# A change to a kernel

A Trainium2 kernel in Tile. Each change is traced through the code before it is run; then its result is given, and at the end why.

## The inputs

From the reference program:

~~~python
D_MODEL = 1024
BATCH = 1
SEQ = 512
DEPTH = 1
CHUNK = 64
D_PLE = 256
D_FF = 2816
D_CONV = 512
CONV_WIDTH = 31
N_HEADS_GLA = 4
D_GLA_K = 256
D_GLA_V = 512
HEAD_K = D_GLA_K // N_HEADS_GLA
HEAD_V = D_GLA_V // N_HEADS_GLA
GATE_RANK = 16
GATE_TAU = 16.0
D_MIX = D_CONV + D_GLA_V
D_IN = 2 * D_CONV + 2 * D_GLA_K + 2 * D_GLA_V + GATE_RANK
EPS = 1e-6
SPLIT_POINTS = (
    D_CONV,
    2 * D_CONV,
    2 * D_CONV + D_GLA_K,
    2 * D_CONV + 2 * D_GLA_K,
    2 * D_CONV + 2 * D_GLA_K + D_GLA_V,
    2 * D_CONV + 2 * D_GLA_K + 2 * D_GLA_V,
)
kernel_name = "hymba_conformer_gla_macaron_block"
_drawn_inputs = setup_inputs
def setup_inputs(seed: int = 0) -> dict:
    key = jax.random.key(seed)
    ks = jax.random.split(key, 24)
    f32 = jnp.float32
    def w(k, shape, fan_in):
        return jax.random.normal(k, shape, f32) * (fan_in ** -0.5)
    def gain(k, shape):
        return 1.0 + 0.05 * jax.random.normal(k, shape, f32)
    def bias(k, shape, scale=0.02):
        return scale * jax.random.normal(k, shape, f32)
    return {
        "x": jax.random.normal(ks[0], (BATCH, SEQ, D_MODEL), f32),
        "p": jax.random.normal(ks[1], (DEPTH, BATCH, SEQ, D_PLE), f32),
        "ffn1_norm": gain(ks[2], (DEPTH, D_MODEL)),
        "ffn1_w_in": w(ks[3], (DEPTH, D_MODEL, 2 * D_FF), D_MODEL),
        "ffn1_w_out": w(ks[4], (DEPTH, D_FF, D_MODEL), D_FF),
        "mix_norm": gain(ks[5], (DEPTH, D_MODEL)),
        "w_in": w(ks[6], (DEPTH, D_MODEL, D_IN), D_MODEL),
        "conv_w": w(ks[7], (DEPTH, CONV_WIDTH, D_CONV), CONV_WIDTH),
        "conv_b": bias(ks[8], (DEPTH, D_CONV)),
        "conv_ln_g": gain(ks[9], (DEPTH, D_CONV)),
        "conv_ln_b": bias(ks[10], (DEPTH, D_CONV)),
        "gate_w_up": w(ks[11], (DEPTH, GATE_RANK, D_GLA_K), GATE_RANK),
        "gate_b": bias(ks[12], (DEPTH, D_GLA_K), 0.1),
        "gla_norm": gain(ks[13], (DEPTH, D_GLA_V)),
        "w_out": w(ks[14], (DEPTH, D_MIX, D_MODEL), D_MIX),
        "ffn2_norm": gain(ks[15], (DEPTH, D_MODEL)),
        "ffn2_w_in": w(ks[16], (DEPTH, D_MODEL, 2 * D_FF), D_MODEL),
        "ffn2_w_out": w(ks[17], (DEPTH, D_FF, D_MODEL), D_FF),
        "ple_norm": gain(ks[18], (DEPTH, D_MODEL)),
        "ple_w_gate": w(ks[19], (DEPTH, D_MODEL, D_MODEL), D_MODEL),
        "ple_w_proj": w(ks[20], (DEPTH, D_PLE, D_MODEL), D_PLE),
        "final_norm": gain(ks[21], (D_MODEL,)),
    }
def setup_inputs(seed=0):
    import zlib
    import numpy as np
    out = dict(_drawn_inputs(seed))
    spreads = {}
    factors = {'conv_b': 4.328,
     'conv_ln_g': 2.813,
     'conv_ln_b': 7.918,
     'gate_b': 4.252,
     'gla_norm': 3.4,
     'ffn2_norm': 3.552,
     'ple_norm': 7.471}
    for name, (base, spread) in spreads.items():
        noise = np.random.default_rng([zlib.crc32(name.encode()), seed]).standard_normal(out[name].shape)
        drawn = base * np.exp(spread * noise) if base else spread * noise
        out[name] = __import__('jax').numpy.asarray(drawn.astype(out[name].dtype))
    for name, factor in factors.items():
        out[name] = (out[name] * factor).astype(out[name].dtype)
    return out
~~~

## The kernel

This version passes the check below. Parts that the changes do not touch are left out, as marked.

~~~python
from contextlib import ExitStack
import concourse.bass as bass
import concourse.tile as tile
from concourse import mybir
from concourse.masks import make_identity
from concourse._compat import with_exitstack
F32 = mybir.dt.float32
F32R = mybir.dt.float32r
I32 = mybir.dt.int32
AF = mybir.ActivationFunctionType
ALU = mybir.AluOpType
PSUM = bass.MemoryType.PSUM
P = 128
SEQ = 512
# ... lines 15 to 22 left out
CH = 64
NCH = SEQ // CH
TB = SEQ // P
# ... lines 26 to 28 left out
HALF = SEQ // 2
CUTS = ((0, 4), (4, 8), (8, 12), (12, 16), (16, 22))
class Ordered:
    def __init__(self, tc, engine):
        self.tc, self.engine, self.on, self.last, self.latest = tc, engine, False, None, None
    def __getattr__(self, name):
        call = getattr(self.engine, name)
        def run(*args, **kwargs):
            inst = call(*args, **kwargs)
            if self.on:
                if self.last is not None:
                    self.behind(inst, self.last)
                self.last = inst
# ... lines 42 to 44 left out
    def behind(self, inst, first):
        self.tc.add_manual_dep(inst.ins, first.ins.name,
# ... lines 47 to 49 left out
def block_kernel(ctx: ExitStack, tc: tile.TileContext, a: dict, out: bass.AP):
    nc = tc.nc
    pe, dve, act, pool = (Ordered(tc, e) for e in (nc.tensor, nc.vector, nc.scalar, nc.gpsimd))
    def in_order(on):
        for e in (pe, dve, act):
            e.on, e.last = on, None
    cp = ctx.enter_context(tc.tile_pool(name="const", bufs=1))
# ... lines 57 to 63 stand in the diff
        return f"{s}_{uid[0]}"
    NA = 20
    NCV = 4
    other = {}
    whole_of = {}
    def bt2(dt=F32R, s="a"):
        t = big.tile([P, 2, SEQ], dt, tag="A", bufs=NA, name=nm(s))
        hi, lo = t[:, 0], t[:, 1]
        whole_of[id(hi)] = hi, t
        return hi, lo
    def bt(dt=F32, s="a"):
        if dt not in other:
            t, other[dt] = bt2(dt, s)
            return t
        return other.pop(dt)
    def cvt(dt=F32, s="cv"):
# ... lines 80 to 104 stand in the diff
    make_identity(nc, ident)
    ones = cp.tile([P, 1], F32, name="ones")
    pool.memset(ones, 1.0)
# ... lines 108 to 111 left out
    nrow = sum(n for _, n in vecs) - 8
    vcols = {}
    def columns(names, n, tile_name, queue):
        row = cp.tile([n, P], F32, name=tile_name + "r")
        col = cp.tile([P, n], F32, name=tile_name)
        r0 = 0
        for name, m in names:
            queue.dma_start(out=row[r0:r0 + m, :], in_=a[name][0].rearrange("(r p) -> r p", p=P))
# ... lines 120 to 122 left out
        def turn():
            ps = aux()
            pe.transpose(ps[:, 0:n], row, ident[:n, :n])
# ... lines 126 to 130 left out
    act.copy(warm, ones)
# ... lines 132 to 134 left out
        for _ in range(zeroed):
            pe.matmul(idle[:, 0:P], zeros, zeros, start=True, stop=True)
        for _ in range(n):
# ... lines 138 to 141 left out
        hi, lo = bt2(s=s) if alloc is bt else (alloc(F32R, s + "H"), alloc(F32R, s + "L"))
# ... lines 143 to 149 left out
        hi, lo = bt2(s=s)
# ... lines 151 to 153 left out
        hi, lo = bt2(s=s)
        act.activation(hi, src, AF.Copy, scale=g)
# ... lines 156 to 159 left out
        return wp.tile([P, 1024], F32, tag="raw", bufs=6, name=nm("wr"))[:, :nk * ncol].rearrange(
            "p (k c) -> p k c", k=nk)
# ... lines 162 to 169 left out
        hi = wp.tile([P, 1024], F32R, tag="wh", bufs=6, name=nm("wh"))
        lo = wp.tile([P, 1024], F32R, tag="wl", bufs=6, name=nm("wl"))
# ... lines 172 to 187 left out
        pe.matmul(ps, wh, xh, start=first, stop=False)
        pe.matmul(ps, wh, xl, start=False, stop=False)
        pe.matmul(ps, wl, xh, start=False, stop=last)
# ... lines 191 to 199 left out
    def rows_of(w, k):
        part, kk = (w[k // 4], k % 4) if isinstance(w, list) else (w, k)
        return part[0][:, kk, :], part[1][:, kk, :]
    def zblock(w, x, mid={}):
        ps = bank()
        for k in range(DC):
            if k in mid:
                mid[k]()
            wh, wl = rows_of(w, k)
            mm3(ps, wh, wl, *x[k], k == 0, k == DC - 1)
        return ps
    def rsqrt_mean(ss, n, w, bufs=3, between=None):
# ... lines 212 to 224 left out
    def spread(col, copy=True):
        ps = aux()
        for j in range(TB):
            pe.transpose(ps[:, j * P:(j + 1) * P], col[:, j:j + 1].to_broadcast([P, P]), ident)
        if not copy:
            return ps
        bc = tmp("bc", bufs=1)
        act.copy(bc, ps)
        return bc
    def colsum(srcs):
        ps = aux()
# ... lines 236 to 243 left out
        t = tmp("cs", 16)[:, :TB]
# ... lines 245 to 247 left out
    class Norm:
        def __init__(self, engine=dve):
            self.engine = engine
            self.acc = bt(s="sqacc")
            self.n = 0
        def add(self, h):
# ... lines 254 to 260 stand in the diff
        def rows(self):
            return rsqrt_mean(colsum([self.acc]), D, TB)
# ... lines 263 to 269 stand in the diff
                end = last and k == ks[-1] and i == 1
                pe.matmul(o, wh[:, k - k0, cs], xh, start=(first and k == ks[0] and i == 0), stop=False, skip_group_check=True)
                pe.matmul(o, wh[:, k - k0, cs], xl, start=False, stop=False, skip_group_check=True)
                pe.matmul(o, wl[:, k - k0, cs], xh, start=False, stop=end, skip_group_check=True)
# ... lines 274 to 285 stand in the diff
    class Right:
        def __init__(self, rows, gname):
            self.rows, self.gname = rows, gname
            self.raw, self.op = {}, {}
# ... lines 290 to 296 stand in the diff
                for jj in range(2):
                    c = 4 * k + 2 * jp + jj
                    act.activation(t[:, jj], hT[c][:, half * HALF:(half + 1) * HALF], AF.Copy, scale=vec(self.gname, c))
        def sums1(self, jp):
            b11, b12 = self.raw[0, 0, jp], self.raw[0, 1, jp]
            sub(b11, b12, b11)
        def sums2(self, jp):
            t1, b12 = self.raw[0, 0, jp], self.raw[0, 1, jp]
            b21, b22 = self.raw[1, 0, jp], self.raw[1, 1, jp]
            sub(b12, b22, b12)
            sub(b22, b22, t1)
            sub(b21, b21, b22)
        def split(self, *names):
            for name in names:
                op = self.op[name] = []
                for jp in range(2):
# ... lines 313 to 332 stand in the diff
            return [go(lambda: self.pieces(0, 0)),
                    go(lambda: self.pieces(1, 0), lambda: self.sums1(0)),
                    go(lambda: self.pieces(0, 1), lambda: self.sums2(0)),
                    go(lambda: self.pieces(1, 1), lambda: self.sums1(1)),
                    go(lambda: self.sums2(1))]
    class Left:
# ... lines 339 to 347 left out
        def tile(self):
            return wp.tile([P, 1024], F32, tag="sm", bufs=2, name=nm("sm")).rearrange("p (k c) -> p k c", k=4)
        def part(self, name, engine=None):
            if name not in self.done:
                self.done[name] = low(self.cut.pop(name, None) or high(getattr(self, name)), engine or dve)
            return self.done[name]
# ... lines 354 to 359 left out
        def s12(self):
            if hasattr(self, "s1"):
                return
            self.s1, self.s2 = self.tile(), self.tile()
# ... lines 364 to 370 left out
        def s4_(self):
            if hasattr(self, "s4"):
                return
            self.s4 = self.a12
            self.sum(self.s4, self.a12, self.s2)
    ffn1_in = a["ffn1_w_in"][0]
    hT = [big.tile([P, SEQ], F32, tag="H", bufs=DC, name=nm("h")) for _ in range(DC)]
    hg, xps, xt, squares = [], [], {}, []
    def load_x(c, n, times=1):
        nt = TB // n
        for h in range(n):
            tile_ = bt(s="x").rearrange("p (t c) -> p t c", t=nt)
            for i in range(times):
                t0, t1 = i * nt // times, (i + 1) * nt // times
                nc.sync.dma_start(out=tile_[:, t0:t1],
                                  in_=a["x"][0, (h * nt + t0) * P:(h * nt + t1) * P, c * P:(c + n) * P]
                                  .rearrange("(t p) c -> p t c", p=P))
            squares.append((tile_, h * nt, nt))
            for i in range(n):
                xt.setdefault(c + i, []).extend(tile_[:, t, i * P:(i + 1) * P] for t in range(nt))
    def turn_x(c, between=None):
        ps = bank()
# ... lines 393 to 399 left out
    def keep_x(c):
        (act.copy if c % 2 else dve.tensor_copy)(hT[c], xps[c])
    ssx = tmp("ssx", 32, bufs=1)
# ... lines 403 to 409 stand in the diff
        dve.tensor_reduce(out=sums[-1][:, t0:t0 + nt], in_=sq, axis=mybir.AxisListType.X, op=ALU.add)
    wraw, wpart = [raw(2, 4 * P) for _ in range(4)], []
    def load_w(k, n, queue=None):
        for i, c0 in enumerate((0, DFF)):
# ... lines 414 to 416 left out
    def split_w(k, n, copy=act.copy, cols=1):
        if k % 2 == 0:
            wpart.append([wp.tile([P, 1024], F32R, tag=t, bufs=6, name=nm(t)).rearrange("p (k c) -> p k c", k=2)
                          for t in ("wh", "wl")])
        hi, lo = (t[:, k % 2:k % 2 + n] for t in wpart[-1])
        src = wraw[k // 2][:, k % 2:k % 2 + n]
        for i in range(cols):
            cs = slice(i * 4 * P // cols, (i + 1) * 4 * P // cols)
            copy(hi[:, :, cs], src[:, :, cs])
        dve.tensor_tensor(out=lo, in0=src, in1=hi.bitcast(F32), op=ALU.subtract)
    def take(k, between):
        wh, wl = (t[:, k % 2] for t in wpart[k // 2])
        xh, xl = hg[k]
        for i, (w, x) in enumerate(((wh, xh), (wl, xh), (wh, xl))):
            for b in (0, 2, 1, 3):
                c0 = (b // 2 + 2 * (b % 2)) * P
                pe.matmul(ps0[b], w[:, c0:c0 + P], x, start=(k == i == 0), stop=(k == DC - 1 and i == 2))
# ... lines 434 to 446 left out
    w1.fetch("a11", "a12")
    made = [columns(vecs[1:], nrow, "vcol", nc.sync), bt(s="cwrow")[0:WIDTH, :],
            bt(s="gwurow")[:, 0:2 * P]]
    nc.sync.dma_start(out=made[1], in_=a["conv_w"][0])
    for i in range(P // RANK):
# ... lines 452 to 458 stand in the diff
    def rows_x():
        ss = tmp("cs", 16)[:, :TB]
        dve.tensor_reduce(out=ss, in_=ssx[:, 0:4 * len(sums)].rearrange("p (i t) -> p t i", t=TB),
                          axis=mybir.AxisListType.X, op=ALU.add)
        mid.append(rsqrt_mean(ss, D, TB, between=lambda: w1.part("a11")))
    for c in range(DC):
        nxt = {0: (1,), 1: (2, 3), 3: (4, 5), 5: (6, 7)}.get(c, ())
# ... lines 466 to 468 left out
        elif c in (3, 5):
# ... lines 470 to 473 left out
        for i in {1: (0, 1), 2: (2,), 3: (3, 4), 4: (5,), 5: (6, 7)}.get(c, ()):
            square_x(i)
        if c == 6:
            rows_x()
            w1.part("a12")
# ... lines 479 to 482 left out
    def constants():
        _, cwrow, gwurow = made
        gwu = cp.tile([P, 2 * P], F32, name="gwu")
        act.copy(gwu, gwurow)
        cw = cp.tile([P, 4 * WIDTH], F32, name="cw")
        ps = aux()
# ... lines 489 to 493 left out
        m1, m2 = (bt(s="m1")[:, 0:4 * CH].rearrange("p (c t) -> p c t", t=CH) for _ in range(2))
# ... lines 495 to 502 left out
        pool.tensor_copy(mask[CH:P], m2[CH:P])
# ... lines 504 to 508 left out
    def drive(units):
        todo = [[] for _ in units]
        for i, (before, _) in enumerate(units):
# ... lines 512 to 514 left out
        for jobs, (_, run) in zip(todo, units):
            for *_, f in sorted(jobs, key=lambda j: (-j[0], j[1])):
# ... lines 517 to 525 left out
    def ffn(w_in, w_out, x, gname, given, first, rsb, hooks, plain, far={}, casts={}, adds=()):
        norm = Norm()
        nhg = []
        got = {}
        npair = DFF // (2 * P)
        start = 1 + len(plain)
# ... lines 532 to 537 stand in the diff
            o = tmp(name)
            dve.tensor_tensor(out=two(o), in0=two(src), in1=row(i), op=ALU.mult)
            return o
        def silu(g):
            s = tmp("s")
            act.activation(s, g, AF.Silu)
# ... lines 544 to 554 stand in the diff
            o = tmp(name)
            dve.tensor_tensor(out=o, in0=ps, in1=got['rsb'], op=ALU.mult)
            return o
        def gated_block(p, s, u, i):
# ... lines 559 to 566 stand in the diff
            if not hasattr(p, "m"):
                p.m = tmp("m", 2 * SEQ, bufs=1).rearrange("p (f c) -> p f c", f=2)
            dve.tensor_tensor(out=p.m[:, :, i * HALF:(i + 1) * HALF], in0=two(u), in1=two(s), op=ALU.mult)
        def act_parts(p):
            c = [c for c, (f0, f1) in enumerate(CUTS) if f0 <= p.f < f1][0]
# ... lines 572 to 583 stand in the diff
                after["m7" if plain else "m5", start] = [gate0] if plain else [lambda: pairs[start + 1].cast("s1", "s3"), gate0]
# ... lines 585 to 604 stand in the diff
            return [lambda: gated(p, s, p.u, 1)]
        def plain_unit(j):
            up, i, k = j // 4, j // 2 % 2, j % 2
            def run(p):
# ... lines 609 to 615 stand in the diff
                for c in range(4):
                    mm3(ps, wh[:, c, cs], wl[:, c, cs], *x.rows[4 * k + c], k == c == 0, k == 1 and c == 3)
                if not k:
                    return []
                if not up:
                    def gate():
                        p.s[i] = silu(scaled(ps, "g1"))
                    return [gate]
                last = [lambda: gated_block(p, p.s[i], scaled(ps, "u1"), i),
                        lambda: act_parts(p) if i else None]
                if i and p is pairs[start - 1]:
                    after["m6", start] = last
                    return []
                return last
            return run
        USES = {"m1": ("a11", m1), "m2": ("a12", m2), "m6": ("s2", m6), "m7": ("s3", m7), "m5": ("s1", m5),
                "m4": ("a22", m4), "m3": ("s4", m3)}
        def unit(kind, i):
            p = pairs[i]
            def go(run):
                left = run(p)
                for f in after.pop((kind, i), ()):
                    f()
                hooks.get((kind, i), lambda *_: None)()
                return left
            if kind[0] == "h":
                j = int(kind[1])
                part, run = (f"a{1 + j // 4}{1 + j % 2}", plain_unit(j)) if j % 4 < 2 else (None, plain_unit(j))
                before = [(9, lambda: p.fetch(part))] if part else []
            else:
                part, run = USES[kind]
                before = []
            if kind in ("m1", "m2"):
                before.append((7, lambda: p.fetch(part)))
            elif kind == "m6":
                before += [(9, lambda: p.fetch("a21", "a22")), (6, p.s12)]
            elif kind in ("m7", "m3"):
                before.append((6, p.s3_ if kind == "m7" else p.s4_))
            if (kind, i) in casts:
                before.append((casts[kind, i], lambda: p.cast(part)))
            if part:
                make = p.add_part if (kind, i) in adds else p.part
                before.append((far.get((kind, i), AHEAD + (kind == "m5")), lambda: make(part)))
            return before, lambda: go(run)
        def second(cut):
            f0, f1 = cut
            last = f1 == CUTS[-1][1]
            kn = f1 - f0
            nk = kn // 2 if last else kn
            ps = {}
            def piece(n, g, begin, final, key=None):
                def get():
                    got[f0, n, g] = load(w_out, f0 + g * nk, nk, n * P, 2 * P)
                def make():
                    got[f0, n, g] = parts(got[f0, n, g])
                def run():
                    left = []
# ... lines 673 to 679 stand in the diff
                            f = f0 + k
                            mm3(ps[n + i], wh[:, kk, cs], wl[:, kk, cs], *pairs[f // 2].acts[f % 2],
                                k == 0, k == kn - 1)
                        if final:
# ... lines 684 to 686 left out
                            if last:
# ... lines 688 to 690 left out
                    if key:
                        hooks.get(key, lambda *_: None)()
# ... lines 693 to 700 left out
                    for h, *_ in left:
                        norm.add(h)
                return [(7, get), (AHEAD, make)], run
            if not last:
                return [piece(n, 0, True, True, ("g2", f0) if n == 0 else None) for n in range(0, DC, 2)]
            return ([piece(n, 0, True, False, ("last", n)) for n in range(0, 6, 2)],
                    [piece(n, 1, False, True, ("rest", n)) for n in range(0, 6, 2)]
                    + [piece(6, 0, True, False, ("rest", 6)), piece(6, 1, False, True, ("rest", 7))])
        units, had = [], set()
        def add(kind, i):
            if 0 <= i < npair and (kind, i) not in had:
                had.add((kind, i))
                units.append(unit(kind, i))
# ... lines 714 to 720 left out
                    due = due[1:]
            if i in cut_of:
                due += second(cut_of[i])
# ... lines 724 to 738 stand in the diff
            units += due[1:2]
            due = due[2:]
            if i in cut_of and i < end:
                due += second(cut_of[i])
        units += half[1:] + rest
        p0 = pairs[0]
        def first_out(norm_of_rows):
            got["rsb"] = norm_of_rows
            for i in range(2):
                s = silu(scaled(first[i][0], "g1"))
                gated_block(p0, s, scaled(first[i][1], "u1"), i)
        late = callable(rsb)
        if not late:
            first_out(rsb)
        opening = ("h0", 1) if plain else ("m1", 1)
# ... lines 754 to 760 stand in the diff
    def sums_hooks(x, names, at):
        h = {}
        for name, key in zip(names, at):
            h[key] = lambda *_, name=name: x.split(name)
        return h
    hooks = sums_hooks(xb, ("t2", "t3", "t1", "t4"), (("h4", 1), ("h5", 1), ("h7", 1), ("m1", 2)))
    w2 = Left(ffn1_in, 4)
    hooks.update({("h0", 1): steps[2], ("h1", 1): steps[3],
                  ("h4", 1): lambda *_: [steps[4](), xb.split("t2")],
                  ("h5", 1): lambda *_: [xb.split("t3"), w2.s12()]})
    hooks.update({("m5", 3): lambda *_: made[0](), ("m5", 4): lambda *_: constants(),
                  ("m4", 10): lambda *_: w_ahead.append(ahead(w_in, D_CONV, 2 * P)),
                  ("last", 4): lambda *_: w_ahead.append(ahead(w_in, 0, 2 * P))})
    FAR = {("h5", 1): 3, ("m1", 2): 3}
    CASTS = {("h5", 1): 4, ("m1", 2): 4}
    ADDS = {("h4", 1), ("m2", 2)}
    hg, norm = ffn(ffn1_in, a["ffn1_w_out"][0], xb, "mix_norm", {0: Left(ffn1_in, 0), 1: w1, 2: w2},
                   (ps0[:2], ps0[2:]), lambda: spread(mid[0]), hooks, (1,), FAR, CASTS, ADDS)
    pool.on = False
# ... lines 780 to 785 left out
    glu, acc, conv = [], [cvt() for _ in range(4)], []
# ... lines 787 to 797 left out
        for _ in range(n):
# ... lines 799 to 851 left out
    ps = bank()
# ... lines 853 to 869 left out
        ps = bank()
        pe.matmul(ps, gwu[:, j * P:(j + 1) * P], glr, start=True, stop=True)
        ab, mn = bt(s="ab"), bt(s="mn")
        act.activation(ab, ps, AF.Abs, bias=vec("gate_b", j))
        act.activation(mn, ps, AF.Relu, bias=nbias[:, j:j + 1], scale=-1.0)
# ... lines 875 to 910 left out
    def end_decay(j):
        ed = bt(s="ed")
        for c in range(NCH):
            cs = slice(c * CH, (c + 1) * CH)
# ... lines 915 to 953 left out
    def tokblock(w, t, mid={}):
        ps = bank()
        ts = slice(t * P, (t + 1) * P)
        i = 0
        for k in range(DC):
            wh, wl = w[k // 2][:2]
            xh, xl = hg[k]
# ... lines 961 to 967 left out
    def scores(j, between):
# ... lines 969 to 974 left out
        for u, (kk, qq) in enumerate(((kneg[j], qdec[j]), (kpos[j], qneg[j]))):
            for c in range(0, NCH, 2):
                for i in range(2):
                    d = slice(i * HK, (i + 1) * HK)
                    for cc in (c, c + 1):
                        s0 = (cc % 2) * CH
                        cs = slice(cc * CH, (cc + 1) * CH)
                        pe.matmul(p4s[i][s0:s0 + CH, u, c // 2, :], kk[d, cs], qq[d, cs], start=True, stop=True)
        hs = [slice(i * CH, (i + 1) * CH) for i in range(2)]
# ... lines 984 to 1002 left out
    def state(j, c):
        st = states[j]
        s4 = st[-1][1] if c % 4 else bt(s="st")
        s = s4[:, (c % 4) * HV:(c % 4 + 1) * HV]
# ... lines 1007 to 1012 left out
        st.append((s, s4))
    ops = []
    so = tmp("so", 16, bufs=1)
# ... lines 1016 to 1018 left out
    def outputs(t2):
        ops.extend([bank(), bank()])
        for t in (2 * t2, 2 * t2 + 1):
            for h in range(4):
                pe.matmul(out_of(t, h), sc[h][:, t, :], vt[t][:, h * HV:(h + 1) * HV],
                          start=(t % 2 == 0 and h < 2), stop=False, skip_group_check=True)
        for t in (2 * t2, 2 * t2 + 1):
            for j in range(2):
                for i in range(2):
                    c = 2 * t + i
                    for h in (2 * j, 2 * j + 1) if c else ():
                        d = slice((h % 2) * HK, (h % 2 + 1) * HK)
# ... lines 1031 to 1037 stand in the diff
    def chain(cs):
        for c in cs:
            for j in range(2):
                state(j, c)
    vt, kdt, wr = [], [], []
    for t in range(TB):
        ps = tokblock(wv, t, {5: lambda: chunk_sums(range(6)),
                             8: lambda: wr.append(high(raw_r[2])),
                             14: lambda: wr.append(high(raw_r[3]))} if t == 3 else {})
# ... lines 1047 to 1050 left out
        elif t == 1:
            taps(4)
        elif t == 2:
# ... lines 1054 to 1061 left out
        act.activation(v, ps, AF.Copy, scale=rs2[:, t:t + 1])
# ... lines 1063 to 1080 left out
    half = [None] * 8
    def part(ps, w, ks, first, last, mid={}):
        for k in ks:
            if k in mid:
                mid[k]()
            (wh, wl), (xh, xl) = rows_of(w, k), mix[k]
            pe.matmul(ps, wh, xh, start=(first and k == ks[0]), stop=False)
            pe.matmul(ps, wl, xh, start=False, stop=False)
            pe.matmul(ps, wh, xl, start=False, stop=(last and k == ks[-1]))
    def first_part(n, w, mid={}):
        ps = bank()
        part(ps, w, range(4, 8), True, False, mid)
        half[n] = (w, ps)
# ... lines 1094 to 1114 left out
        act.activation(r, ps, AF.Silu, scale=rs[:, t:t + 1])
# ... lines 1116 to 1153 left out
        for _ in steps:
# ... lines 1155 to 1168 left out
    for c in range(4):
        dve.tensor_tensor(out=acc[c], in0=acc[c], in1=mub, op=ALU.subtract)
        sq = bt(s="lnsq")
# ... lines 1172 to 1198 left out
    def wout_h(n, ps):
        h = hT[n]
        dve.tensor_tensor(out=h, in0=ps, in1=h, op=ALU.add)
        g, (hi, lo) = vec("ffn2_norm", n), bt2(s="hg")
        act.activation(hi, h, AF.Copy, scale=g)
        sq = norm.acc if n == 0 else bt(s="sq")
# ... lines 1205 to 1216 left out
    w0.part("a12")
    for k in range(4):
        for n in range(3):
            w, ps = half[n]
            wh, wl = rows_of(w, k)
            pe.matmul(ps, wh, mix[k][0], start=False, stop=False)
            pe.matmul(ps, wl, mix[k][0], start=False, stop=False)
        for n in range(3):
            pe.matmul(half[n][1], rows_of(half[n][0], k)[0], mix[k][1], start=False, stop=(k == 3))
    pT = []
    def turn_p(k):
        ps = aux()
        for t in range(TB):
            pe.transpose(ps[:, t * P:(t + 1) * P], ptok[t][:, k * P:(k + 1) * P], ident)
        hi, lo = bt2(s="pT")
        act.copy(hi, ps)
        dve.tensor_tensor(out=lo, in0=ps, in1=hi.bitcast(F32), op=ALU.subtract)
        pT.append((hi, lo))
    for n in range(7):
        if n > 2:
            part(half[n][1], half[n][0], range(0, 4), False, True)
        wout_h(n, half[n][1])
# ... lines 1239 to 1241 left out
    part(half[7][1], half[7][0], range(0, 4), False, True)
    wout_h(7, half[7][1])
    flush()
# ... lines 1245 to 1253 stand in the diff
                mid[k]()
            wh, wl = p.part(f"a{1 + up}{1 + k // 4}")
            mm3(ps, wh[:, k % 4, cs], wl[:, k % 4, cs], *hg[k], k == 0, k == DC - 1)
# ... lines 1257 to 1263 left out
    w2.fetch("a11", "a12")
# ... lines 1265 to 1267 left out
    u0 = plain_block(w0, 1, 0, {4: lambda: mid.append(norm.rows())})
    steps[3]()
    w1.add_part("a11", "a12")
# ... lines 1271 to 1273 left out
    xb.split("t2", "t3")
    w2.add_part("a11")
    w1.add_part("a22")
    w1.part("s2")
    w1.s3_()
    u1_ = plain_block(w0, 1, 1)
    xb.split("t1")
    w1.part("s3")
# ... lines 1282 to 1285 left out
    q11, q21, q12, q22, b11, b21, t2, wproj = ([] for _ in range(8))
# ... lines 1287 to 1289 left out
        for jp in range(2):
            to.append(narrow(tag, bufs, "wq"))
            fetch(to[-1], w_gate, 4 * k + 2 * jp, 2, e * SEQ, SEQ)
    praw, s1, n2, gfin = [], [], [], []
# ... lines 1294 to 1299 left out
        hi, lo = (wp.tile([P, 1024], F32R, tag=t, bufs=6, name=nm(t)).rearrange("p (k c) -> p k c", k=2)
                  for t in ("wh", "wl"))
# ... lines 1302 to 1307 left out
        s1.append(two(bt(s="s1")))
        n2.append(two(bt(s="n2")))
        for jj in range(2):
# ... lines 1311 to 1341 left out
    a11, a12, a21, a22 = of_rows(0, 0), of_rows(1, 0), of_rows(0, 1), of_rows(1, 1)
# ... lines 1343 to 1345 left out
        for jj in range(2):
# ... lines 1347 to 1349 left out
        for jj in range(2):
# ... lines 1351 to 1354 left out
        hi, lo = (two(t) for t in bt2(s="s"))
# ... lines 1356 to 1359 left out
        hi, lo = (two(t) for t in bt2(s="s"))
        for jj in range(2):
# ... lines 1362 to 1366 left out
    def times(ps, x, w, first=False, last=False, blocks=((0, 1),), cols=slice(0, SEQ)):
        for group in blocks:
            for k in range(4):
                xh, xl = x[k]
                wh, wl = (t[:, k % 2, cols] for t in w[k // 2][:2])
                for i in group:
                    ts = slice(i * P, (i + 1) * P)
                    o = ps[i][:, cols]
                    begin, end = first and k == 0, last and k == 3
# ... lines 1376 to 1381 left out
    def inputs(t, e, spare=False):
        wh, wl = wproj[e][:2]
        ts = slice(t * P, (t + 1) * P)
        pq, pt = bank(), aux() if spare else bank()
        for k in range(2):
            xh, xl = pT[k]
# ... lines 1388 to 1393 left out
    def parts_of(t, e, z, pq, pt, c0=0, c1=SEQ, by=act):
        cs = slice(c0, c1)
        first = t not in hf
# ... lines 1397 to 1402 left out
        sg, junk = tmp("s"), tmp("u1")
# ... lines 1404 to 1423 left out
        for _ in parts_of(*args):
# ... lines 1425 to 1435 left out
    def times_root(t):
        _, r, q = roots[t]
# ... lines 1438 to 1442 left out
    def put(t, e, y):
        nc.sync.dma_start(out=out[0, t * P:(t + 1) * P, e * SEQ:(e + 1) * SEQ], in_=y)
# ... lines 1445 to 1452 left out
    def whole(t, e, *args):
        body(t, e, *args)
        root(t)
        newton(t)
# ... lines 1457 to 1464 stand in the diff
        dve.tensor_tensor(out=o, in0=ps, in1=o, op=ALU.add)
        return o
    in_order(False)
# ... lines 1468 to 1472 left out
    x_, y_ = [bank(), bank()], [bank(), bank()]
    times(x_, a11, b11, first=True)
    second_sum(0)
    second_sum(1)
    dve.behind(dve.latest, summed)
    row_sums(1)
# ... lines 1479 to 1485 stand in the diff
    b3 = [added(later_high(t)) for t in t3]
    rs = norm.rows()
    i0 = inputs(0, 0)
    z0 = plus(y_[0], m1[0])
    i1 = inputs(1, 0, True)
    z1 = plus(y_[1], m1[1])
    times(x_, n2_, b2)
# ... lines 1493 to 1495 left out
    for jp in range(2):
        pool.dma_start(out=t2[jp], in_=w_gate[(4 + 2 * jp) * P:(6 + 2 * jp) * P, 0:SEQ]
                       .rearrange("(k p) c -> p k c", p=P), accum_op=ALU.add)
    pool.on = False
# ... lines 1500 to 1502 left out
    b1 = [parts(t1[0])]
    both = tmp("m", 2 * SEQ, bufs=1).rearrange("p (f c) -> p f c", f=2)
    for i in range(2):
        act.copy(both[:, i], x_[i])
    w_ = [bank(), bank()]
    times(w_, s3_, b3, first=True)
    s1_ = split_rows(s1, 0)
    row_last(0)
    b1.append(parts(t1[1]))
    s1_ += split_rows(s1, 1)
    row_last(1)
# ... lines 1514 to 1520 stand in the diff
    i3 = inputs(3, 1, True)
    z3 = plus(w_[1], x5[1])
    times(w_, a22, b4, last=True)
    body(2, 1, z2, *i2)
    body(3, 1, z3, *i3)
    b22 = [added(later_high(t)) for t in q22]
    s4_ = [x for jp in range(2) for x in split_rows(n2, jp)]
    i2 = inputs(2, 0)
    z2 = plus(w_[0], both[:, 0])
    i3 = inputs(3, 0, True)
    z3 = plus(w_[1], both[:, 1])
    whole(2, 0, z2, *i2)
    i0 = inputs(0, 1)
    times(x_, s4_, b22, last=True, blocks=((0,),))
    whole(3, 0, z3, *i3)
    cols = [slice(0, HALF), slice(HALF, SEQ)]
    times(x_, s4_, b22, last=True, blocks=((1,),), cols=cols[0])
    i1 = inputs(1, 1, True)
    for engine in (act, dve):
        engine.on, engine.last = True, None
    t0, t1a = parts_of(0, 1, x_[0], *i0), parts_of(1, 1, x_[1], *i1, 0, HALF, dve)
# ... lines 1542 to 1545 left out
    times(x_, s4_, b22, last=True, blocks=((1,),), cols=cols[1])
# ... lines 1547 to 1551 left out
    body(1, 1, x_[1], *i1, HALF, SEQ, dve)
# ... lines 1553 to 1556 left out
    nh = tmp("nh", 16, bufs=1)[:, 0:1]
    dve.tensor_scalar(nh, ms, -0.5, None, ALU.mult)
    dve.scalar_tensor_tensor(out=q, in0=r, scalar=nh, in1=r, op0=ALU.mult, op1=ALU.mult)
# ... lines 1560 to 1566 stand in the diff
def kernel(**inputs):
    import numpy as np
    import concourse.bacc as bacc
# ... lines 1570 to 1572 left out
    for name in _INS:
        v = np.ascontiguousarray(inputs[name])
        arrays[f"in_{name}"] = v
        aps[name] = nc.dram_tensor(f"in_{name}", v.shape, mybir.dt.from_np(v.dtype), kind="ExternalInput").ap()
    out = nc.dram_tensor("out", (1, SEQ, D), F32, kind="ExternalOutput").ap()
# ... lines 1578 to 1581 left out
~~~

## The check

Each version is built for the chip and then run in the instruction-level simulator with its race detector on. The run must end, and the outputs must be finite and agree with the reference within bounds. A version can fail by a data race, a semaphore race, a deadlock, NaN or inf, wrong values, a read of memory that it has not written, or a refusal by the build. The simulator fills memory that was never written with NaN and refuses most reads of bytes that still belong to an earlier tile. Tile gives a tile its slot at its first write; tiles of one tag take their slots in the order in which the code first writes them, while other ready work may be reordered; a deadlock over slots is found when the kernel is built.

## Change 1, to the kernel above

~~~diff
--- before.py
+++ after.py
@@ -57,7 +57,8 @@
     big = ctx.enter_context(tc.tile_pool(name="big", bufs=1))
     wp = ctx.enter_context(tc.tile_pool(name="w", bufs=1))
     tp = ctx.enter_context(tc.tile_pool(name="tmp", bufs=2))
-    pp = ctx.enter_context(tc.tile_pool(name="ps", bufs=8, space=PSUM))
+    stack, mode = [], [1]
+    ctx.callback(lambda: close_to(0))
     uid = [0]
     def nm(s):
         uid[0] += 1
@@ -80,25 +81,33 @@
         return big.tile([P, SEQ], dt, tag="CV", bufs=NCV, name=nm(s))
     def tmp(s, w=SEQ, dt=F32, bufs=2):
         return tp.tile([P, w], dt, tag=s, bufs=bufs, name=nm(s))
-    wide, turn_no, narrow_only = [None, None], [0], [True]
-    def region(double):
-        if wide[0] != double:
-            if wide[1] is not None:
-                wide[1].close()
-            wide[:] = double, ExitStack()
-            wide.append(wide[1].enter_context(tc.tile_pool(name=nm("pw"), bufs=1, space=PSUM)))
-        return wide[-1]
-    def bank2():
-        return region(True).tile([P, 2, SEQ], F32, tag="mm2", bufs=1, name=nm("pd"))
+    def close_to(n):
+        while len(stack) > n:
+            stack.pop()[1].close()
+    def region(*names):
+        for level, name in enumerate(names):
+            if len(stack) <= level or stack[level][0] != name:
+                close_to(level)
+                es = ExitStack()
+                stack.append((name, es, es.enter_context(tc.tile_pool(name=nm("p" + name), bufs=1, space=PSUM))))
+        return stack[len(names) - 1][2]
+    def psum(pool_, n, shape, tag="mm"):
+        return pool_.tile(shape, F32, tag=tag, bufs=n, name=nm("pd" if len(shape) == 3 else "ps"))
+    def bank():
+        if mode[0] == 0:
+            return psum(region("all"), 7, [P, SEQ])
+        return psum(region("fixed", "singles"), 3, [P, SEQ])
+    def fixed():
+        return psum(region("fixed"), 2, [P, SEQ])
     def spare():
-        return region(False).tile([P, SEQ], F32, tag="mm", bufs=2, name=nm("ps"))
-    def bank():
-        turn_no[0] += 1
-        if not narrow_only[0] and turn_no[0] % 7 in (5, 6):
-            return spare()
-        return pp.tile([P, SEQ], F32, tag="mm", bufs=5, name=nm("ps"))
+        return psum(region("fixed", "singles", "spare"), 2, [P, SEQ])
+    def double(last=False):
+        kind = ("fixed", "doubles" if mode[0] == 2 else "singles", "double")
+        return psum(region(*kind) if last else region(*kind[:2]), 1 if last else 2, [P, 2, SEQ])
     def aux():
-        return pp.tile([P, SEQ], F32, tag="aux", bufs=1, name=nm("ax"))
+        if mode[0] == 2:
+            return fixed()
+        return psum(region("all") if mode[0] == 0 else region("fixed", "singles"), 1, [P, SEQ], "aux")
     zeros = cp.tile([P, P], F32, name="zeros")
     dve.memset(zeros, 0.0)
     ident = cp.tile([P, P], F32, name="ident")
@@ -254,7 +263,7 @@
             if self.n == 0:
                 act.activation(self.acc, h, AF.Square)
             else:
-                sq = tmp("sq", bufs=3)
+                sq = tmp("sq", 2 * SEQ)[:, 0:SEQ]
                 act.activation(sq, h, AF.Square)
                 self.engine.tensor_tensor(out=self.acc, in0=self.acc, in1=sq, op=ALU.add)
             self.n += 1
@@ -263,7 +272,7 @@
     def mul(ps, w, x, first, last, ks=range(4)):
         (wh, wl), k0 = w, ks[0]
         for k in ks:
-            xh, xl = x[k]
+            xh, xl = x[k][:2]
             for i in range(2):
                 cs = slice(i * P, (i + 1) * P)
                 o = ps[:, i * HALF:(i + 1) * HALF]
@@ -274,12 +283,14 @@
     def two(t):
         return t.rearrange("p (k c) -> p k c", k=2)
     def mul2(ps, w, x, first, last):
+        if len(ps.shape) == 2:
+            return mul(ps, w, x, first, last)
         wh, wl = w
         at = [(k, i, slice(i * P, (i + 1) * P)) for k in range(4) for i in range(2)]
         for k, i, cs in at:
-            pe.matmul(two(ps[:, i]), wh[:, k, cs], x[k][0], start=(first and k == 0), stop=False, skip_group_check=True)
+            pe.matmul(two(ps[:, i]), wh[:, k, cs], x[k][2], start=(first and k == 0), stop=False, skip_group_check=True)
         for k, i, cs in at:
-            pe.matmul(ps[:, i, 0:HALF], wl[:, k, cs], x[k][1], start=False, stop=last and k == 3, skip_group_check=True)
+            pe.matmul(ps[:, i, 0:HALF], wl[:, k, cs], x[k][0], start=False, stop=last and k == 3, skip_group_check=True)
     def sub(out, x, y):
         dve.tensor_tensor(out=out, in0=x, in1=y, op=ALU.subtract)
     T_KEYS = {"t2": (1, 1), "t3": (0, 1), "t1": (0, 0), "t4": (1, 0)}
@@ -290,7 +301,9 @@
             for k in range(2):
                 for half in range(2):
                     hs = slice(half * HALF, (half + 1) * HALF)
-                    self.op[f"b{k + 1}{half + 1}"] = [tuple(t[:, hs] for t in rows[4 * k + c]) for c in range(4)]
+                    self.op[f"b{k + 1}{half + 1}"] = [
+                        (*(t[:, hs] for t in rows[4 * k + c]), whole_of[id(rows[4 * k + c][0])][1][:, :, hs])
+                        for c in range(4)]
         def pieces(self, k, jp):
             for half in range(2):
                 t = self.raw[k, half, jp] = two(bt(s="xg"))
@@ -313,20 +326,17 @@
                     src = self.raw.pop((*T_KEYS[name], jp))
                     if name == "t4":
                         for jj in range(2):
-                            hi, lo = self.op["b12"][2 * jp + jj]
+                            hi, lo, _ = self.op["b12"][2 * jp + jj]
                             act.copy(hi, src[:, jj])
                             sub(lo, src[:, jj], hi.bitcast(F32))
-                            op.append((whole_of[id(self.rows[2 * jp + jj][0])][1][:, :, HALF:], hi))
+                            op.append(self.op["b12"][2 * jp + jj])
                         continue
                     pair_ = bt2(s=name)
                     hi, lo = (two(t) for t in pair_)
                     act.copy(hi, src)
                     sub(lo, src, hi.bitcast(F32))
-                    if name == "t3":
-                        whole = whole_of[id(pair_[0])][1]
-                        op += [(whole[:, :, jj * HALF:(jj + 1) * HALF], hi[:, jj]) for jj in range(2)]
-                    else:
-                        op += [(hi[:, jj], lo[:, jj]) for jj in range(2)]
+                    whole = whole_of[id(pair_[0])][1]
+                    op += [(hi[:, jj], lo[:, jj], whole[:, :, jj * HALF:(jj + 1) * HALF]) for jj in range(2)]
         def steps(self):
             def go(*todo):
                 return lambda *_: [f() for f in todo]
@@ -403,7 +413,7 @@
     sums = []
     def square_x(i):
         tile_, t0, nt = squares[i]
-        sq = tmp("sq", bufs=3).rearrange("p (t c) -> p t c", t=nt)
+        sq = tmp("sq", 2 * SEQ)[:, 0:SEQ].rearrange("p (t c) -> p t c", t=nt)
         act.activation(sq, tile_, AF.Square)
         if t0 == 0:
             sums.append(ssx[:, 4 * len(sums):4 * len(sums) + 4])
@@ -452,7 +462,7 @@
         nc.sync.dma_start(out=made[2][i * RANK:(i + 1) * RANK, :], in_=a["gate_w_up"][0])
     turn_x(0, turn_vec)
     warm_up(4)
-    ps0 = [bank(), bank(), spare(), spare()]
+    ps0 = [fixed(), fixed(), spare(), spare()]
     split_w(0, 1, dve.tensor_copy, 2)
     split_x(0)
     mid = []
@@ -532,6 +542,8 @@
         after = {}
         end = npair - 1
         pairs = {i: given.get(i) or Left(w_in, 2 * i) for i in range(npair)}
+        for i, p in pairs.items():
+            p.wide = start + 2 <= i < end
         def row(i):
             return got['rsb'][:, i * HALF:(i + 1) * HALF].unsqueeze(1).to_broadcast([P, 2, HALF])
         def times_row(src, i, name):
@@ -544,11 +556,14 @@
             return s
         def plus(ps, t, i, name):
             o = tmp(name)
-            if len(ps.shape) == 3:
+            if len(ps.shape) == 2:
+                dve.tensor_tensor(out=o, in0=ps, in1=t, op=ALU.add)
+            elif len(t.shape) == 2:
                 dve.tensor_tensor(out=two(o), in0=ps[:, :, 0:HALF], in1=two(t), op=ALU.add)
                 dve.tensor_tensor(out=two(o), in0=ps[:, :, HALF:], in1=two(o), op=ALU.add)
             else:
-                dve.tensor_tensor(out=o, in0=ps, in1=t, op=ALU.add)
+                dve.tensor_tensor(out=t, in0=ps, in1=t, op=ALU.add)
+                dve.tensor_tensor(out=two(o), in0=t[:, :, 0:HALF], in1=t[:, :, HALF:], op=ALU.add)
             dve.tensor_tensor(out=two(o), in0=two(o), in1=row(i), op=ALU.mult)
             return o
         def scaled(ps, name):
@@ -559,8 +574,11 @@
             if not hasattr(p, "m"):
                 p.m = tmp("m", 2 * SEQ, bufs=1).rearrange("p (f c) -> p f c", f=2)
             dve.tensor_tensor(out=p.m[:, i], in0=u, in1=s, op=ALU.mult)
-        def snap(ps, name, **kw):
-            o = tmp(name, **kw)
+        def snap(ps, name):
+            if len(ps.shape) == 3:
+                o = two(tmp(name, 2 * SEQ)) if name == "sq" else big.tile([P, 2, SEQ], F32, tag="A", bufs=NA, name=nm(name))
+            else:
+                o = tmp(name, 2 * SEQ)[:, 0:SEQ] if name == "sq" else tmp(name, bufs=1)
             act.copy(o, ps)
             return o
         def gated(p, s, u, i):
@@ -572,12 +590,13 @@
             to = cvt if c % 2 == 0 and p.f == CUTS[c][0] else bt
             p.acts = [split(p.m[:, f, :], "act", to) for f in range(2)]
         def m1(p):
-            p.x = bank()
-            mul(p.x, p.part("a11"), x.op["b11"], True, False)
-            p.a = snap(p.x, "sq", bufs=3)
+            mode[0] = 2 if p.wide else 1
+            p.x = double() if p.wide else bank()
+            mul2(p.x, p.part("a11"), x.op["b11"], True, False)
+            p.a = snap(p.x, "sq")
         def m2(p):
-            p.y = bank()
-            mul(p.y, p.part("a12"), x.op["b21"], True, True)
+            p.y = double() if p.wide else bank()
+            mul2(p.y, p.part("a12"), x.op["b21"], True, True)
             def gate0():
                 p.s0 = silu(plus(p.y, p.a, 0, "g1"))
             if p is pairs[start]:
@@ -585,20 +604,27 @@
                 return []
             return [gate0]
         def m6(p):
-            mul(p.x, p.part("s2"), x.op["t2"], False, False)
-            p.u2 = snap(p.x, "u2", bufs=1)
+            mul2(p.x, p.part("s2"), x.op["t2"], False, False)
+            p.u2 = snap(p.x, "u2")
         def m7(p):
-            p.w = bank2()
+            p.w = double(True)
             mul2(p.w, p.part("s3"), x.op["t3"], True, False)
         def m5(p):
-            mul(p.x, p.part("s1"), x.op["t1"], False, False)
-            p.u = plus(p.w, snap(p.x, "sq", bufs=3), 1, "u1")
+            mul2(p.x, p.part("s1"), x.op["t1"], False, False)
+            p.u = plus(p.w, snap(p.x, "sq"), 1, "u1")
         def m4(p):
             mul2(p.w, p.part("a22"), x.op["t4"], False, True)
             gated(p, p.s0, plus(p.w, p.u2, 0, "u1"), 0)
         def m3(p):
-            mul(p.x, p.part("s4"), x.op["b22"], False, True)
-            s = silu(times_row(p.x, 1, "g1"))
+            mul2(p.x, p.part("s4"), x.op["b22"], False, True)
+            if p.wide:
+                o = tmp("g1")
+                act.copy(two(o), p.x[:, :, 0:HALF])
+                dve.tensor_tensor(out=two(o), in0=p.x[:, :, HALF:], in1=two(o), op=ALU.add)
+                dve.tensor_tensor(out=two(o), in0=two(o), in1=row(1), op=ALU.mult)
+                s = silu(o)
+            else:
+                s = silu(times_row(p.x, 1, "g1"))
             if p is pairs[end]:
                 return [lambda: gated(p, s, p.u, 1), lambda: act_parts(p)]
             after["m6", p.f // 2 + 1] = [lambda: act_parts(p)]
@@ -609,7 +635,7 @@
                 if not j:
                     p.g, p.s = {}, {}
                 if not k:
-                    p.x = bank()
+                    p.x = (fixed if j == 6 else bank)()
                 ps = p.x
                 wh, wl = p.part(f"a{1 + up}{1 + k}")
                 cs = slice(i * P, (i + 1) * P)
@@ -673,7 +699,7 @@
                     wh, wl = got.pop((f0, n, g))
                     for i in range(2):
                         if begin:
-                            ps[n + i] = (spare if last and n == 4 else bank)()
+                            ps[n + i] = ({2: bank, 4: spare}.get(n, fixed) if last else fixed)()
                         cs = slice(i * P, (i + 1) * P)
                         for kk in range(nk):
                             k = g * nk + kk
@@ -724,15 +750,16 @@
         for unit_ in (("m1", start), ("m2", start), ("m1", start + 1)):
             add(*unit_)
         for i in range(start, npair):
+            add("m1", i)
+            add("m2", i)
             add("m6", i)
             add("m7", i)
             add("m5", i)
             if i == end:
                 half, rest = second(cut_of[i])
                 units.append(half[0])
-            else:
-                add("m1", i + 1)
-            add("m2", i + 1)
+            elif i == start:
+                add("m2", i + 1)
             units += due[:1]
             add("m4", i)
             add("m3", i)
@@ -754,7 +781,7 @@
         more = hooks.get(opening, lambda *_: None)
         hooks[opening] = lambda *_: (first_out(rsb()) if late else None, act_parts(p0), more())
         drive(units)
-        narrow_only[0], turn_no[0] = False, 0
+        mode[0] = 0
         return nhg, norm
     w_in = a["w_in"][0]
     w_ahead = []
@@ -1031,7 +1058,7 @@
                         pe.matmul(out_of(t, h)[i * CH:(i + 1) * CH], qdec[j][d, c * CH:(c + 1) * CH],
                                   states[j][c][0][d], start=False, stop=(t % 2 == j == 1), skip_group_check=True)
         for t in (2 * t2, 2 * t2 + 1):
-            junk = tmp("sq", bufs=3)
+            junk = tmp("sq", 2 * SEQ)[:, 0:SEQ]
             for h in range(4):
                 act.activation(junk[:, h * HV:(h + 1) * HV], out_of(t, h), AF.Square,
                                accum_out=so[:, 4 * t + h:4 * t + h + 1])
@@ -1245,9 +1272,9 @@
     for sq in squares[1:]:
         dve.tensor_tensor(out=norm.acc, in0=norm.acc, in1=sq, op=ALU.add)
     hg = nhg
-    narrow_only[0] = True
+    mode[0] = 1
     def plain_block(p, up, i, mid={}):
-        ps = (spare if i else bank)()
+        ps = (spare if i else fixed)()
         cs = slice(i * P, (i + 1) * P)
         for k in range(DC):
             if k in mid:
@@ -1457,8 +1484,8 @@
         times_root(t)
         first_half(t, 1 - e)
         second_half(t, e)
-    def kept(ps, name, **kw):
-        o = tmp(name, **kw)
+    def kept(ps, name):
+        o = tmp(name, 2 * SEQ)[:, 0:SEQ]
         act.copy(o, ps)
         return o
     def plus(ps, o):
@@ -1479,7 +1506,7 @@
     t1, t3 = q11, q12
     n2_ = [x for jp in range(2) for x in split_rows(n2, jp)]
     project(0)
-    m1 = [kept(p_, "sq", bufs=3) for p_ in x_]
+    m1 = [kept(p_, "sq") for p_ in x_]
     times(y_, a12, b21, first=True, last=True)
     b2 = [low(later_high(t)) if t is t2[1] else parts(t) for t in t2]
     pool.on, pool.last = True, None
@@ -1514,7 +1541,7 @@
     project(1)
     times(x_, s1_, b1)
     b4 = [low(later_high(t)) for t in t2]
-    x5 = [kept(p_, "sq", bufs=3) for p_ in x_]
+    x5 = [kept(p_, "sq") for p_ in x_]
     squared = act.latest
     i2 = inputs(2, 1)
     z2 = plus(w_[0], x5[0])
@@ -1560,7 +1587,6 @@
     dve.scalar_tensor_tensor(out=q, in0=q, scalar=1.5, in1=r, op0=ALU.add, op1=ALU.mult)
     scaled_out(1, 0, hf[1])
     second_half(1, 1)
-    wide[1].close()
 _INS = ["x", "p", "ffn1_norm", "ffn1_w_in", "ffn1_w_out", "mix_norm", "w_in", "conv_w", "conv_b",
         "conv_ln_g", "conv_ln_b", "gate_w_up", "gate_b", "gla_norm", "w_out", "ffn2_norm",
         "ffn2_w_in", "ffn2_w_out", "ple_norm", "ple_w_gate", "ple_w_proj", "final_norm"]
~~~

### Trace

1. Hunks in order.
 - Pools: `pp` and `wide` are replaced by a stack of PSUM pools. Level names are "all", "fixed", "singles", "doubles", "spare" and "double".
 - `Norm.add`, `square_x`, the `outputs` junk, `snap` and `kept`: tag "sq" goes from 3 buffers of [P, 512] to `tmp("sq", 2 * SEQ)`, which has the default `bufs=2` and 1024 columns.
 - `mul`, `mul2`, `Right`: operand tuples gain a third member, the hi/lo pair view.
 - `ps0`: two `fixed`, two `spare`.
 - `ffn`: `p.wide = start + 2 <= i < end`, plus shape cases in `plus` and `snap`. `m1` to `m3` may use double banks, and j == 6 takes `fixed`.
 - `second`: fixed, bank and spare banks. The unit order changes: `m1`, `m2` of pair i come first in trip i.
 - Tail: `mode[0]` becomes 0 after `drive` and 1 before ffn2. The final `wide[1].close()` is gone, with `ctx.callback` in its place.

2. Bank sums.
 - Mode 0: 7 + 1 = 8.
 - Mode 1: 2 fixed + 3 singles + 1 aux + 2 spare, or one double of 2 banks, = 8.
 - Mode 2: 2 fixed + 2×2 doubles + 2 for the last double = 8, and `aux` becomes `fixed()` with no bank of its own.
 All three fill exactly 8 banks, so space does not refuse it.

3. Is a pool closed while its tiles still have accesses to be traced? In ffn1, `plain=(1,)` gives start = 2, npair = 11, end = 10, and wide pairs 4 to 9. Pair 3's last PSUM use is in `m3(3)`, which runs `silu(times_row(p.x, ...))` at once and defers only SBUF work. `m1(4)` follows and closes "singles". Pair 3's `p.w` ended at `m4(3)`. At the far end `m3(9)` precedes `m1(10)`, which closes "doubles". `spare` for n == 4 comes after `m4(10)`, so closing "double" is safe too. At the start, `first_out` reads the spare banks in the opening hook, before `m7(start)` closes "spare". Nothing dangles here.

4. Are the wide products complete? `mul2` first pass: wh against `x[k][2]`, a [P, 2, 256] view, fills both halves with wh·hi and wh·lo. The second pass adds wl·hi into `0:HALF` through `x[k][0]`. All three terms are present. `plus` with a 3-D `t` computes `t = ps + t`, then adds the halves of `t`, with at most one PSUM input each. `m3` wide copies one half to SBUF with `act.copy`, then adds the other, again one PSUM input. The start flags look dangerous: for k = 0, i = 0 and i = 1 go to `ps[:, 0]` and `ps[:, 1]`, which are separate 2 KiB banks, so neither clears the other. The third tuple member for "t4" comes from `self.op["b12"]`, whose hi and lo are rewritten first by `act.copy(hi, ...)` and `sub(lo, ...)`. The values hold.

5. `fixed` as aux in mode 2: `constants` runs in the hook at ("m5", 4), where pair 4 is wide. The last `second` piece before it stands after `m3(3)`, with m1, m2, m6 and m7 units in between. The drive lines that flush the deferred evacuations are left out, so this is not closed exactly. The distance of four units makes a held slot there unlikely.

6. Now tag "sq", from three slots to two. How many are live at once? In ffn1 with start = 2:
 - `m1(2)` writes a(2) into slot 0 and `m1(3)` writes a(3) into slot 1.
 - `m6(2)` uses "u2", and `m7(2)` uses none.
 - `after["m7" if plain else "m5", start]` with plain set runs gate0(2) after `m7(2)`, so a(2) has its last reader.
 - `m5(2)` snaps into slot 0.
 This fits in two.

7. The same trips in ffn2. `opening = ("h0", 1) if plain else ("m1", 1)` and the preparation of `w1.part("s2")`, `w1.s3_()` and `w1.part("s3")` point to plain = () and start = 1, though the call itself is left out.
 - Units before the loop: `m1(1)`, `m2(1)`, `m1(2)`. `p.a = snap(p.x, "sq")` gives a(1) slot 0 and a(2) slot 1. Pairs 1 and 2 are narrow, but the tag and count are the same.
 - `m2(1)`: `p is pairs[start]`, so gate0 goes to `after["m5", 1]` and [] is returned. a(1) is unread so far.
 - `m6(1)` and `m7(1)`: no reader of a(1).
 - `m5(1)`: `p.u = plus(p.w, snap(p.x, "sq"), 1, "u1")`. The snap is a third "sq" tile. Its `act.copy` needs a(1) or a(2) released.
 - a(1)'s reader is `plus(p.y, p.a, 0, "g1")` in gate0, run by `go` after `run(p)` returns, so traced after m5's `plus`. a(2)'s reader comes with `m2(2)`, which `add("m2", i + 1)` puts after `m5(1)`.
 The before version needed exactly three slots here and had `bufs=3`.

8. Could gate0's add be scheduled ahead of m5's add? With `dve.on`, `Ordered.run` puts each Vector instruction behind `self.last`. gate0's adds then stand behind m5's adds. The m5 add reads the snap. The snap waits for a(1)'s slot, and the slot waits for gate0's add. That is a cycle: snap → m5 add → gate0 add → release of a(1) → snap. a(2) offers no way out, as its reader is later still on the same Vector chain. The line turning ordering on is not printed, but `in_order(False)` stands after the ffn2 section, so it is on there. Without the chain the gate add could go first and break the cycle.

9. Remaining "sq" uses. `m1 = [kept(p_, "sq") ...]` fills both slots, and x5 then needs both back. The bodies that consume z0 and z1 are in left-out lines, so this stays open. `outputs` uses one junk tile at a time. Slot size grows by 2 KiB per partition in total (6 to 8 KiB), and wide u2 goes to tag "A". The SBUF total cannot be formed.

10. Weighing: banks, pool lifetimes and the arithmetic hold. The first fault expected is the slot cycle on "sq" at `m5(1)` of the second ffn, found when the kernel is built and therefore ahead of any runtime result. What remains uncertain is the unseen line that switches ordering on and the unseen ffn2 call. The forecast is a deadlock.

Verdict before the run: it deadlocks (chance of passing: 19 in 100).

### Result

The version deadlocked.

~~~text
DeadlockException: Deadlock detected!
Tile wr_260_1484 (needed by I-1485, InstDMACopy from kernel.py::172) is waiting for a slot of tag 'raw' of pool 'w' (bufs=6); all of that tag's slots are held by wr_192_1065, wr_225_1283, wr_229_1307, wr_230_1309, wr_231_1311, wr_239_1347.
Tile act_238_1344 (needed by I-1345, InstTensorCopy from kernel.py::37) is waiting for a slot of tag 'A' of pool 'big' (bufs=20); all of that tag's slots are held by act_190_1059, act_191_1062, act_237_1341, cwrow_23_151, hg_34_186, hg_36_208, hg_41_238, hg_42_241, hg_50_295, hg_51_298, hg_59_350, hg_60_353, sqacc_74_420, t1_126_639, t1_127_642, t2_110_565, t2_111_568, t3_116_593, t3_117_596, u2_236_1339.
If the tiles on a line above must be live at the same time, raise bufs= for their tag or give some of them another tag.
  line 1604, in kernel: with tile.TileContext(nc) as tc:
~~~

## Trying a fix

The 'A' line lists 20 holders: 8 hg, 6 of t1 to t3, sqacc_74, cwrow_23, act_190, act_191, act_237 and u2_236. `m6` snaps u2, then `after` runs `act_parts` of the pair before, whose second tile is act_238, the 21st. The wide branch of `snap` moved u2 there. cwrow_23 goes at `("m5", 4)`; u2_236 goes at `m4`, both later. The 'raw' line is likely a stall behind it. u2 needs no 'A' slot: its two halves can be added into the old 512-column tile, which `plus` already accepts. Raising `NA` would cost 4 KiB. Step 7 names a second shortage, on "sq": a(1), a(2) and the snap of `m5(1)` exceed two buffers. Running `gate0` after `m7` releases a(1) first.

~~~diff
--- before.py
+++ after.py
@@ -576,6 +576,11 @@
             dve.tensor_tensor(out=p.m[:, i], in0=u, in1=s, op=ALU.mult)
         def snap(ps, name):
+            if len(ps.shape) == 3 and name != "sq":
+                o = tmp(name, bufs=1)
+                act.copy(two(o), ps[:, :, 0:HALF])
+                dve.tensor_tensor(out=two(o), in0=ps[:, :, HALF:], in1=two(o), op=ALU.add)
+                return o
             if len(ps.shape) == 3:
-                o = two(tmp(name, 2 * SEQ)) if name == "sq" else big.tile([P, 2, SEQ], F32, tag="A", bufs=NA, name=nm(name))
+                o = two(tmp(name, 2 * SEQ))
             else:
                 o = tmp(name, 2 * SEQ)[:, 0:SEQ] if name == "sq" else tmp(name, bufs=1)
@@ -601,5 +606,7 @@
                 p.s0 = silu(plus(p.y, p.a, 0, "g1"))
             if p is pairs[start]:
-                after["m7" if plain else "m5", start] = [gate0] if plain else [lambda: pairs[start + 1].cast("s1", "s3"), gate0]
+                after["m7", start] = [gate0]
+                if not plain:
+                    after["m5", start] = [lambda: pairs[start + 1].cast("s1", "s3")]
                 return []
             return [gate0]
~~~

Tag 'A' returns to 20 live tiles at the second act tile, and u2 keeps its single 2 KiB buffer, released by `m4` before the next `m6`. The added Vector read has one PSUM input and precedes the `m5` products. In the second ffn `gate0` now frees a(1) before the third "sq" tile. Open risks are `fixed` serving as `aux` under `constants`, whose holders rest on unseen `drive` lines, and the two "sq" buffers in the tail. Chance of passing: 57 in 100.

The patched version passed the check.

The run confirms that the two patches together pass the build and the check; the patched version was not run on a chip. The first patch cures the 'A' shortage. No run tested the `gate0` move alone, so the "sq" shortage, which rests on the left-out ffn2 call and ordering line, is not proven. Given up are the unsummed wide u2, since `m5` products now wait for its Vector add, and the later place of `gate0`.

## Why change 1 failed

The rule that decides the case is that a tag's slots must cover every tile of it live at one time, whatever space the pool has. Before the change `snap` took u2 with `tmp(name, **kw)` and `bufs=1`, from a tag of its own. An `'A'` that was full at the second act tile of pair 3 therefore still had room for it.

No holder can be counted on to go first. Each `second((4, 8))` piece that reads the act tiles of pair 2 also reads those of pair 3 in its later matmuls. The last uses of u2 and of the convolution rows are also traced after the act tiles of pair 3, and likely stand behind the act work in the chains of `Ordered`, though the line that turns them on is not printed.

On a chip. The build stops while the instructions are being ordered, so no program exists and nothing reaches a chip.

The trace in hindsight. The outcome was reached by a wrong cause. Steps 7 and 8 decided it on "sq" in the second ffn, while the message names `'A'` in the first.

Step 10 is false where it says "The first fault expected is the slot cycle on "sq" at `m5(1)`". The first is at `m6(4)`. Step 9 wrote "wide u2 goes to tag "A"" but counted no tenants.

The "sq" cycle was never reached by a build: the failing version stopped before it, and the patched version moves `gate0` ahead of `m5`.

Steps 7 and 8 rested on the unprinted ffn2 call and ordering line, step 5 on left-out drive lines and a guess of distance. The pass shows that step 5's bank concern and the tail's "sq" uses in step 9 do not fail the patched version, but it does not settle the cycle of steps 7 and 8.

To carry over. When a change moves a temporary into a shared tag whose `bufs` is fixed, count every tenant live at its first write and at the next few first writes of that tag, including tiles whose last reader is a later hook.
